# A change to a kernel

A Trainium2 kernel in Tile. Each change is traced through the code before it is run; then its result is given, and at the end why.

## The inputs

From the reference program:

~~~python
D_MODEL = 2048
BATCH = 1
SEQ = 1024
DEPTH = 1
D_MIX = D_MODEL
RWKV_W = D_MIX // 2
HGRN_W = D_MIX - RWKV_W
RWKV_HEAD = 64
RWKV_HEADS = RWKV_W // RWKV_HEAD
HGRN_EXPAND = 128
HGRN_HEADS = HGRN_W // HGRN_EXPAND
HGRN_DV = HGRN_W // HGRN_HEADS
DECAY_LORA = 96
A_LORA = 96
CHUNK = 64
NORM_EPS = 1e-6
LNX_EPS = 64e-5
N_RWKV_COLS = 4 * RWKV_W + DECAY_LORA + A_LORA
N_HGRN_COLS = 4 * HGRN_W
N_IN = N_RWKV_COLS + N_HGRN_COLS
kernel_name = "hymba_rwkv7_hgrn2_layer"
_first_inputs = setup_inputs
_narrow_inputs = setup_inputs
_drawn_inputs = setup_inputs
def setup_inputs(seed: int = 0) -> dict:
    key = jax.random.key(seed)
    ks = jax.random.split(key, 20)
    f32 = jnp.float32
    nrm = lambda k, s, sc: (jax.random.normal(k, s, f32) * sc)
    return {
        "x": nrm(ks[0], (BATCH, SEQ, D_MODEL), 1.0),
        "norm_g": 1.0 + nrm(ks[1], (DEPTH, D_MODEL), 0.02),
        "w_in": nrm(ks[2], (DEPTH, D_MODEL, N_IN), D_MODEL ** -0.5),
        "mu": jax.random.uniform(ks[3], (DEPTH, N_RWKV_COLS), f32, 0.0, 1.0),
        "w0": jax.random.uniform(ks[4], (DEPTH, RWKV_W), f32, -4.0, 0.0),
        "w2": nrm(ks[5], (DEPTH, DECAY_LORA, RWKV_W), 0.1),
        "a0": nrm(ks[6], (DEPTH, RWKV_W), 0.1),
        "a2": nrm(ks[7], (DEPTH, A_LORA, RWKV_W), 0.1),
        "k_k": 0.85 + nrm(ks[8], (DEPTH, RWKV_W), 0.02),
        "k_a": 1.0 + nrm(ks[9], (DEPTH, RWKV_W), 0.02),
        "r_k": nrm(ks[10], (DEPTH, RWKV_HEADS, RWKV_HEAD), 0.1),
        "lnx_w": 1.0 + nrm(ks[11], (DEPTH, RWKV_W), 0.02),
        "lnx_b": nrm(ks[12], (DEPTH, RWKV_W), 0.01),
        "hgrn_norm_g": 1.0 + nrm(ks[13], (DEPTH, HGRN_W), 0.02),
        "lb_param": nrm(ks[14], (DEPTH + 1, HGRN_W), 0.1),
        "w_out": nrm(ks[15], (DEPTH, D_MIX, D_MODEL), D_MIX ** -0.5),
        "final_g": 1.0 + nrm(ks[16], (D_MODEL,), 0.02),
    }
def setup_inputs(seed=0):
    import zlib
    import numpy as np
    out = dict(_first_inputs(seed))
    spreads = {}
    factors = {'a0': 4.554,
     'k_k': 8.0,
     'k_a': 8.0,
     'lnx_w': 8.0,
     'lnx_b': 8.0,
     'hgrn_norm_g': 7.459,
     'final_g': 2.899}
    for name, (base, spread) in spreads.items():
        noise = np.random.default_rng([zlib.crc32(name.encode()), seed]).standard_normal(out[name].shape)
        drawn = base * np.exp(spread * noise) if base else spread * noise
        out[name] = __import__('jax').numpy.asarray(drawn.astype(out[name].dtype))
    for name, factor in factors.items():
        out[name] = (out[name] * factor).astype(out[name].dtype)
    return out
def setup_inputs(seed=0):
    out = dict(_narrow_inputs(seed))
    wider = {'k_k': 11.39,
     'k_a': 3.76,
     'lnx_w': 5.09,
     'lnx_b': 10.34,
     'hgrn_norm_g': 4.25,
     'final_g': 3.26}
    for name, times in wider.items():
        mean = out[name].mean()
        out[name] = (mean + times * (out[name] - mean)).astype(out[name].dtype)
    return out
def setup_inputs(seed=0):
    import zlib
    import numpy as np
    out = dict(_drawn_inputs(seed))
    spreads = {}
    factors = {}
    for name, (base, spread) in spreads.items():
        noise = np.random.default_rng([zlib.crc32(name.encode()), seed]).standard_normal(out[name].shape)
        drawn = base * np.exp(spread * noise) if base else spread * noise
        out[name] = __import__('jax').numpy.asarray(drawn.astype(out[name].dtype))
    for name, factor in factors.items():
        out[name] = (out[name] * factor).astype(out[name].dtype)
    return out
~~~

## The kernel

This version passes the check below.

~~~python
import math
from contextlib import ExitStack
import numpy as np
import concourse.bass as bass
import concourse.tile as tile
from concourse import mybir
F32 = mybir.dt.float32
F32R = mybir.dt.float32r
U8 = mybir.dt.uint8
AF = mybir.ActivationFunctionType
ALU = mybir.AluOpType
AX = mybir.AxisListType
P = 128
T = 1024
D = 2048
W = 1024
HT = 512
NK = D // P
NP = 8
LORA = 96
KS = 8
C0 = math.exp(-0.5)
NORM_EPS = 1e-6
LNX_EPS = 64e-5
R0, K0, V0, G0, WD0, AD0 = 0, W, 2 * W, 3 * W, 4 * W, 4 * W + LORA
HQ0 = 4 * W + 2 * LORA
HF0, HI0, HG0 = HQ0 + W, HQ0 + 2 * W, HQ0 + 3 * W
VMU, VW0, VA0, VKK, VKA, VRK, VLW, VLB, VHN, VLP, VMWD, VMAD, NVEC = (
    0, 32, 40, 48, 56, 64, 72, 80, 88, 96, 112, 113, 114,
)
CID, CBU, CPB, CPK, CBO, CO2, CRS, CIQ, NCST = 0, 128, 256, 512, 768, 896, 898, 1410, 1666
LEVELS = (1, 2, 4, 8, 16, 32)
def shape_constants():
    c = np.zeros((P, NCST), np.float32)
    p = np.arange(P)
    c[:, CID : CID + P] = np.eye(P)
    hs, ss = (p // 32) % 2, 32 * (p // 64) + p % 32
    c[:, CBU : CBU + P] = hs[:, None] == (p // 64)[None, :]
    t = np.arange(64)
    for base, s in ((CPB, ss), (CPK, p % 64)):
        le = s[:, None] <= t[None, :]
        lt = s[:, None] < t[None, :]
        c[:, base : base + 256] = np.concatenate([le, lt, lt, le], axis=1)
    c[:, CBO : CBO + P] = (p // 64)[:, None] == (p // 64)[None, :]
    c[:, CO2 : CO2 + 2] = (p // 64)[:, None] == np.arange(2)[None, :]
    c[:, CRS : CRS + HT] = (np.arange(HT) % 64 != 0)[None, :]
    q = p // 32
    iq = np.arange(8)[None, :, None] + 8 * q[:, None, None] == np.arange(32)[None, None, :]
    c[:, CIQ : CIQ + 256] = iq.reshape(P, 256)
    m = np.zeros((P, P + 64 * len(LEVELS)), np.uint8)
    m[:, :P] = np.eye(P)
    u = np.arange(64)
    for l, b in enumerate(LEVELS):
        lo = 2 * b * (u // b)
        m[:, P + 64 * l : P + 64 * (l + 1)] = (p[:, None] >= lo) & (p[:, None] < lo + b)
    return c, m
class Layer:
    def __init__(self, ctx, tc):
        self.tc, self.nc = tc, tc.nc
        self.cp = ctx.enter_context(tc.tile_pool(name="const", bufs=1))
        self.ps = ctx.enter_context(tc.tile_pool(name="ps", bufs=1, space=bass.MemoryType.PSUM))
        self.dr = ctx.enter_context(tc.tile_pool(name="dr", bufs=1, space=bass.MemoryType.DRAM))
    def constants(self, cst, msk, vecs):
        nc, cp = self.nc, self.cp
        self.cst = cp.tile([P, CIQ], F32, name="cst")
        self.csrc = cst
        self.msk = cp.tile([P, P + 64 * len(LEVELS)], U8, name="msk")
        self.vec = cp.tile([P, NVEC], F32, name="vec")
        nc.sync.dma_start(out=self.vec, in_=vecs)
        nc.sync.dma_start(out=self.cst, in_=cst[:, 0:CIQ])
        nc.sync.dma_start(out=self.msk, in_=msk)
        self.ident = self.cst[:, CID : CID + P]
        self.mhalf = cp.tile([P, 8], F32, name="mhalf")
        nc.vector.memset(self.mhalf, -0.5)
        v = self.vec
        self.omu = cp.tile([P, 34], F32, name="omu")
        nc.vector.tensor_scalar(self.omu[:, 0:32], v[:, VMU : VMU + 32], -1.0, 1.0, op0=ALU.mult, op1=ALU.add)
        nc.vector.tensor_scalar(self.omu[:, 32:34], v[:, VMWD : VMWD + 2], -1.0, 1.0, op0=ALU.mult, op1=ALU.add)
        self.hw0 = cp.tile([P, NP], F32, name="hw0")
        self.ha0 = cp.tile([P, NP], F32, name="ha0")
        self.hka = cp.tile([P, NP], F32, name="hka")
        self.oka = cp.tile([P, NP], F32, name="oka")
        self.hhn = cp.tile([P, NP], F32, name="hhn")
        for dst, off in ((self.hw0, VW0), (self.ha0, VA0), (self.hka, VKA), (self.hhn, VHN)):
            nc.vector.tensor_scalar_mul(dst, v[:, off : off + NP], 0.5)
        nc.vector.tensor_scalar(self.oka, self.hka, -1.0, 1.0, op0=ALU.mult, op1=ALU.add)
        l0, l1 = v[:, VLP : VLP + NP], v[:, VLP + NP : VLP + 2 * NP]
        mx = cp.tile([P, NP], F32, name="lbmx")
        e = cp.tile([P, 2, NP], F32, name="lbe")
        nc.vector.tensor_tensor(mx, l0, l1, op=ALU.max)
        nc.vector.tensor_tensor(e[:, 0, :], l0, mx, op=ALU.subtract)
        nc.vector.tensor_tensor(e[:, 1, :], l1, mx, op=ALU.subtract)
        nc.scalar.activation(e, e, AF.Exp)
        nc.vector.tensor_tensor(mx, e[:, 0, :], e[:, 1, :], op=ALU.add)
        nc.vector.reciprocal(mx, mx)
        lb = cp.tile([P, NP], F32, name="lb")
        nc.vector.tensor_tensor(lb, e[:, 0, :], mx, op=ALU.mult)
        self.fm = cp.tile([P, NP], F32, name="fm")
        self.fc = cp.tile([P, NP], F32, name="fc")
        nc.vector.tensor_scalar(self.fm, lb, -0.5, 0.5, op0=ALU.mult, op1=ALU.add)
        nc.vector.tensor_tensor(self.fc, lb, self.fm, op=ALU.add)
    def scan_state(self, ctx):
        nc = self.nc
        self.sp = ctx.enter_context(self.tc.tile_pool(name="scan", bufs=1))
        sp = self.sp
        self.S = sp.tile([P, NP, P], F32, name="S")
        self.HS = sp.tile([P, NP, P], F32, name="HS")
        self.carry = sp.tile([P, 34], F32, name="carry")
        self.AT = sp.tile([P, 4, P], F32, name="AT")
        self.Ep = sp.tile([P, 8, 65], F32, name="Ep")
        self.Bb = sp.tile([P, 8, P], F32, name="Bb")
        self.Kb = sp.tile([P, 8, P], F32, name="Kb")
        self.Vt = sp.tile([P, 8, P], F32, name="Vt")
        self.TT = sp.tile([P, 8, P], F32, name="TT")
        self.Pb = sp.tile([64, 8, 64], F32, name="Pb")
        self.Xh = sp.tile([64, 8, 64], F32, name="Xh")
        for t in (self.S, self.HS, self.AT, self.Bb, self.Kb, self.Vt, self.TT, self.Pb, self.Xh):
            nc.gpsimd.memset(t, 0.0)
        nc.gpsimd.memset(self.Ep[:, :, 0:1], 1.0)
    def psum(self, tag, bufs):
        return self.ps.tile([P, 512], F32, name=tag, tag=tag, bufs=bufs)
    def pg(self):
        return self.psum("g", 2)
    def pm(self):
        return self.psum("m", 3)
    def pc(self):
        return self.psum("c", 3)
    def tmp(self, name, bufs=1, n=HT, parts=P, tag=None):
        return self.sp.tile([parts, n], F32, name=name, tag=tag or name, bufs=bufs)
    def shifted(self, dst, ps, col, mu, half, rows=P):
        nc = self.nc
        s = self.tmp("shift", 2, HT + 1)
        nc.scalar.activation(s[:rows, 1:], ps[:rows, :], AF.Copy, scale=mu[:rows])
        if half == 0:
            nc.gpsimd.memset(s[:rows, 0:1], 0.0)
            nc.gpsimd.tensor_copy(self.carry[:rows, col : col + 1], s[:rows, HT : HT + 1])
        else:
            nc.gpsimd.tensor_copy(s[:rows, 0:1], self.carry[:rows, col : col + 1])
        nc.vector.scalar_tensor_tensor(
            dst, ps[:rows, :], self.omu[:rows, col : col + 1], s[:rows, 0:HT], op0=ALU.mult, op1=ALU.add
        )
    def rwkv_evac(self, which, i, half, ps):
        nc = self.nc
        mu = self.vec[:, VMU + 8 * which + i : VMU + 8 * which + i + 1]
        t = self.tmp(("r_", "k_", "v_", "g_")[which], (1, 1, 1, 2)[which])
        self.shifted(t, ps, 8 * which + i, mu, half)
        if which == 3:
            th = self.tmp("th", 2)
            nc.scalar.activation(th, t, AF.Tanh, scale=0.5)
            nc.vector.scalar_tensor_tensor(t, th, 1.0, t, op0=ALU.add, op1=ALU.mult)
        return t
    def hgrn_evac(self, which, i, ps):
        nc = self.nc
        if which == 0:
            th = self.tmp("th", 2)
            nc.scalar.activation(th, ps, AF.Tanh, scale=0.5)
            f = self.tmp("hf")
            nc.vector.tensor_scalar(
                f, th, self.fm[:, i : i + 1], self.fc[:, i : i + 1], op0=ALU.mult, op1=ALU.add
            )
            k = self.tmp("hk")
            nc.vector.tensor_scalar(k, f, -1.0, 1.0, op0=ALU.mult, op1=ALU.add)
            return f, k
        if which == 1:
            q = self.sp.tile([P, 4, 192], F32, name="hq", tag="hq")
            nc.scalar.copy(q[:, :, 0:P], ps.rearrange("p (c t) -> p c t", c=4))
            return q
        if which == 2:
            v = self.tmp("hv")
            nc.scalar.copy(v, ps)
            return v
        th = self.tmp("th", 2)
        nc.scalar.activation(th, ps, AF.Tanh, scale=0.5)
        g = self.tmp("hg")
        nc.vector.scalar_tensor_tensor(g, th, 1.0, ps, op0=ALU.add, op1=ALU.mult)
        return g
    def hgrn_scan(self, i, half, f, k, q, v, g, y):
        nc, ident = self.nc, self.ident
        nch = 4
        cs = [slice(c * P, (c + 1) * P) for c in range(nch)]
        pt = self.pm()
        for c in range(nch):
            nc.tensor.transpose(pt[:, cs[c]], v[:, cs[c]], ident)
        vt = self.tmp("hvt")
        nc.scalar.copy(vt, pt)
        qp = self.tmp("hqp")
        nc.vector.tensor_tensor(
            qp.rearrange("p (c t) -> p c t", c=nch), q[:, :, 0:P], f.rearrange("p (c t) -> p c t", c=nch), op=ALU.mult
        )
        nc.scalar.copy(q[:, :, P:192], qp.rearrange("p (c u e) -> p c u e", c=nch, e=2)[:, :, :, 1])
        yield
        yield
        AT = self.AT
        for c0 in (0, 2):
            pl = self.pm()
            plv = pl[:, 0:384].rearrange("p (c n) -> p c n", c=2)
            for c in (0, 1):
                nc.tensor.matmul(plv[:, c, :], lhsT=k[:, cs[c0 + c]], rhs=q[:, c0 + c, :], start=True, stop=True)
            nc.vector.copy_predicated(
                AT[:, c0 : c0 + 2, :], self.msk[:, 0:P].unsqueeze(1).broadcast_to([P, 2, P]), plv[:, :, 0:P]
            )
            nc.vector.copy_predicated(
                AT[:, c0 : c0 + 2, :].rearrange("p c (u e) -> p c u e", e=2)[:, :, :, 1],
                self.msk[:, P : P + 64].unsqueeze(1).broadcast_to([P, 2, 64]),
                plv[:, :, P:192],
            )
            yield
        tot = f
        for l in range(1, 8):
            b = 1 << l
            h = b // 2
            n = HT // b
            tv = tot.rearrange("p (n e) -> p n e", e=2)
            kv = k.rearrange("p (n e j) -> p n e j", e=2, j=h)
            qv = qp.rearrange("p (n e j) -> p n e j", e=2, j=h)
            nc.vector.tensor_tensor(
                kv[:, :, 0, :], kv[:, :, 0, :], tv[:, :, 1:2].broadcast_to([P, n, h]), op=ALU.mult
            )
            nc.vector.tensor_tensor(
                qv[:, :, 1, :], qv[:, :, 1, :], tv[:, :, 0:1].broadcast_to([P, n, h]), op=ALU.mult
            )
            nt = self.sp.tile([P, n], F32, name=f"tot{b}")
            nc.vector.tensor_tensor(nt, tv[:, :, 0], tv[:, :, 1], op=ALU.mult)
            tot = nt
            yield
            yield
            if b == P:
                break
            pl = self.pm()
            rows = P if b < 64 else 64
            for c in range(nch):
                nc.tensor.matmul(
                    pl[:rows, c * 64 : (c + 1) * 64],
                    lhsT=k[:, c * P : c * P + rows],
                    rhs=qp[:, cs[c]].rearrange("p (n e j) -> p n e j", e=2, j=b)[:, :, 1, :],
                    start=True,
                    stop=True,
                )
            if b < 64:
                m = self.msk[:, P + 64 * l : P + 64 * (l + 1)]
                nc.vector.copy_predicated(
                    AT.rearrange("p c (n e j) -> p c n e j", e=2, j=b)[:, :, :, 1, :],
                    m.rearrange("p (n j) -> p n j", j=b).unsqueeze(1).broadcast_to([P, nch, 64 // b, b]),
                    pl[:, 0:256].rearrange("p (c n j) -> p c n j", c=nch, j=b),
                )
            else:
                nc.scalar.copy(AT[0:64, :, 64:P], pl[0:64, 0:256].rearrange("p (c j) -> p c j", c=nch))
            yield
        pk = self.pm()
        for c in range(nch):
            nc.tensor.transpose(pk[:, cs[c]], k[:, cs[c]], ident)
        kt = self.tmp("hkt", tag="hq")
        nc.scalar.copy(kt, pk)
        yield
        yield
        psu = self.pm()
        for c in range(nch):
            nc.tensor.matmul(psu[:, cs[c]], lhsT=kt[:, cs[c]], rhs=vt[:, cs[c]], start=True, stop=True)
        st = self.sp.tile([P, 3, P], F32, name="hst")
        S0 = self.HS[:, i, :]
        s3 = self.sp.tile([P, P], F32, name="hs3")
        states = [S0, st[:, 0, :], st[:, 1, :], st[:, 2, :], s3]
        for c in range(nch):
            nc.vector.scalar_tensor_tensor(
                states[c + 1], states[c], tot[:, c : c + 1], psu[:, cs[c]], op0=ALU.mult, op1=ALU.add
            )
        yield
        yield
        po = self.pm()
        for c in range(nch):
            nc.tensor.matmul(po[:, cs[c]], lhsT=AT[:, c, :], rhs=vt[:, cs[c]], start=True, stop=False)
            nc.tensor.matmul(po[:, cs[c]], lhsT=qp[:, cs[c]], rhs=states[c], start=False, stop=True)
        nc.gpsimd.tensor_copy(S0, s3)
        ss = self.tmp("hss", 1, 8)
        sq = self.tmp("th", 2)
        for c in range(nch):
            nc.scalar.activation(sq[:, cs[c]], po[:, cs[c]], AF.Square, accum_out=ss[:, c : c + 1])
        nc.gpsimd.tensor_scalar(ss[:, 0:nch], ss[:, 0:nch], 1.0 / P, NORM_EPS, op0=ALU.mult, op1=ALU.add)
        nc.gpsimd.tensor_tensor(ss[:, 4 : 4 + nch], ss[:, 0:nch], self.mhalf[:, 0:nch], op=ALU.pow)
        yield
        yield
        yield
        yield
        on = self.tmp("on", tag="hv")
        for c in range(nch):
            nc.scalar.activation(on[:, cs[c]], po[:, cs[c]], AF.Copy, scale=ss[:, 4 + c : 5 + c])
        yield
        yield
        pt = self.pm()
        for c in range(nch):
            nc.tensor.transpose(pt[:, cs[c]], on[:, cs[c]], ident)
        yt = self.tmp("yt", tag="hf")
        nc.vector.scalar_tensor_tensor(yt, pt, self.hhn[:, i : i + 1], g, op0=ALU.mult, op1=ALU.mult)
        nc.sync.dma_start(out=y, in_=yt)
    def rwkv_scan(self, i, half, r, k, v, g, thwd, adm, w2, a2, lsc, xsc, y):
        nc, sp, ident, cst = self.nc, self.sp, self.ident, self.cst
        Ep, Bb, Kb, Vt, TT = self.Ep, self.Bb, self.Kb, self.Vt, self.TT
        col = slice(i * P, (i + 1) * P)
        one = lambda tile_, off=0: tile_[:, off + i : off + i + 1]
        ch = lambda x: x.rearrange("p (c t) -> p c t", t=64)
        wa = sp.tile([LORA, 2, P], F32, name="wa")
        nc.sync.dma_start(out=wa[:, 0, :], in_=w2[:, col])
        nc.sync.dma_start(out=wa[:, 1, :], in_=a2[:, col])
        kk = self.tmp("kk")
        nc.scalar.activation(kk, k, AF.Copy, scale=one(self.vec, VKK))
        ksq = self.tmp("ksq")
        nc.scalar.activation(ksq, kk, AF.Square)
        yield
        yield
        yield
        pz = self.pm()
        nc.tensor.matmul(pz, lhsT=wa[:, 0, :], rhs=thwd, start=True, stop=True)
        thw = self.tmp("th", 2)
        nc.scalar.activation(thw, pz, AF.Tanh, scale=0.5, bias=one(self.hw0))
        nc.vector.tensor_scalar_add(thw, thw, 1.0)
        G = self.tmp("G", tag="km")
        nc.vector.tensor_tensor_scan(G, cst[:, CRS : CRS + HT], thw, initial=0.0, op0=ALU.mult, op1=ALU.add)
        nc.scalar.activation(Ep[:, :, 1:65], ch(G), AF.Exp, scale=-0.5 * C0)
        Em = self.tmp("Em")
        nc.scalar.activation(Em, G, AF.Exp, scale=0.5 * C0)
        yield
        pz = self.pm()
        nc.tensor.matmul(pz, lhsT=wa[:, 1, :], rhs=adm, start=True, stop=True)
        tha = self.tmp("th", 2)
        nc.scalar.activation(tha, pz, AF.Tanh, scale=0.5, bias=one(self.ha0))
        yield
        pn = self.pm()
        for c in range(8):
            nc.tensor.matmul(
                pn[0:64, 2 * c : 2 * c + 2], lhsT=ksq[:, 64 * c : 64 * c + 64], rhs=cst[:, CO2 : CO2 + 2],
                start=True, stop=True,
            )
        D2 = self.tmp("D2", 1, 8)
        for b in (0, 1):
            for h in (0, 1):
                nc.vector.tensor_scalar(
                    D2[64 * b + 32 * h : 64 * b + 32 * h + 32, :],
                    pn[32 * b : 32 * b + 32, h : 16 : 2],
                    1e-24, -2.0, op0=ALU.max, op1=ALU.mult,
                )
        nc.vector.reciprocal(D2, D2)
        yield
        AR = sp.tile([P, 4, 4, 64], F32, name="AR")
        par = lambda x: x.rearrange("p (j e t) -> p j e t", e=2, t=64)
        Ev = Ep.rearrange("p (j e) t -> p j e t", e=2)
        nc.vector.tensor_tensor(AR[:, :, 1:3, :], par(kk), Ev[:, :, :, 0:64], op=ALU.mult)
        yield
        km = self.tmp("km")
        nc.vector.tensor_scalar(km, tha, one(self.hka), one(self.oka), op0=ALU.mult, op1=ALU.add)
        nc.vector.tensor_tensor(km, km, k, op=ALU.mult)
        yield
        ab = k
        nc.vector.scalar_tensor_tensor(ab, tha, 1.0, kk, op0=ALU.add, op1=ALU.mult)
        yield
        for h in (0, 1):
            hp = slice(64 * h, 64 * h + 64)
            nc.vector.tensor_tensor(
                Bb.rearrange("p c (b h t) -> p c b h t", b=2, h=2)[hp, :, :, h, :],
                ab.rearrange("p (c b t) -> p c b t", b=2, t=32)[hp],
                Em.rearrange("p (c b t) -> p c b t", b=2, t=32)[hp],
                op=ALU.mult,
            )
            yield
        nc.vector.tensor_tensor(AR[:, :, 0:4:3, :], par(r), Ev[:, :, :, 1:65], op=ALU.mult)
        yield
        PB = sp.tile([P, 8, P], F32, name="PB")
        PBv = PB.rearrange("p (j e) t -> p j (e t)", e=2)
        for q in (0, 1):
            yield
            pp = self.pm()
            for c in range(4 * q, 4 * q + 4):
                nc.tensor.matmul(
                    pp[:, (c % 4) * P : (c % 4 + 1) * P], lhsT=Bb[:, c, :],
                    rhs=AR[:, c // 2, 2 * (c % 2) : 2 * (c % 2) + 2, :], start=True, stop=True,
                )
            for c in range(4 * q, 4 * q + 4):
                nc.vector.scalar_tensor_tensor(
                    PB[:, c, :], pp[:, (c % 4) * P : (c % 4 + 1) * P], D2[:, c : c + 1],
                    cst[:, CPB + (c % 2) * P : CPB + (c % 2 + 1) * P], op0=ALU.mult, op1=ALU.mult,
                )
        yield
        for b in (0, 1):
            for h in (0, 1):
                rows = slice(64 * b + 32 * h, 64 * b + 32 * h + 32)
                for e in (0, 1):
                    nc.sync.dma_start(
                        out=lsc[b, e::2, h, :, :].rearrange("j s t -> s j t"),
                        in_=PBv[rows, :, 64 + 64 * e + 32 * b : 96 + 64 * e + 32 * b],
                    )
        L = sp.tile([P, 32, 32], F32, name="L")
        for q in range(4):
            nc.sync.dma_start(out=L[32 * q : 32 * q + 32], in_=lsc.rearrange("b c h s t -> (b c h) s t"))
        X = sp.tile([P, 8, 32], F32, name="X")
        nc.sync.dma_start(out=X.rearrange("p j t -> p (j t)"), in_=self.csrc[:, CIQ : CIQ + 256])
        for h in (0, 1):
            hp = slice(64 * h, 64 * h + 64)
            nc.vector.tensor_tensor(Kb[hp, :, 64 * h : 64 * h + 64], ch(km)[hp], ch(Em)[hp], op=ALU.mult)
            yield
        for q in (0, 1):
            pt = self.pm()
            for c in range(4 * q, 4 * q + 4):
                nc.tensor.transpose(pt[0:64, (c % 4) * P : (c % 4 + 1) * P], v[:, 64 * c : 64 * c + 64], ident)
            for h in (0, 1):
                nc.scalar.copy(
                    Vt[64 * h : 64 * h + 64, 4 * q : 4 * q + 4, 64 * h : 64 * h + 64],
                    pt[0:64, :].rearrange("p (c h n) -> p c h n", c=4, h=2)[:, :, h, :],
                )
            yield
        PK = sp.tile([P, 8, P], F32, name="PK")
        for q in (0, 1):
            pp = self.pm()
            for c in range(4 * q, 4 * q + 4):
                nc.tensor.matmul(
                    pp[:, (c % 4) * P : (c % 4 + 1) * P], lhsT=Kb[:, c, :],
                    rhs=AR[:, c // 2, 2 * (c % 2) : 2 * (c % 2) + 2, :], start=True, stop=True,
                )
            nc.vector.tensor_tensor(
                PK[:, 4 * q : 4 * q + 4, :].rearrange("p (j e) t -> p j (e t)", e=2),
                pp.rearrange("p (j x) -> p j x", j=2),
                cst[:, CPK : CPK + 256].unsqueeze(1).broadcast_to([P, 2, 256]),
                op=ALU.mult,
            )
            yield
        rk = self.tmp("ksq")
        nc.vector.scalar_tensor_tensor(rk, km, one(self.vec, VRK), r, op0=ALU.mult, op1=ALU.mult)
        for h in (0, 1):
            for e in (0, 1):
                nc.scalar.copy(
                    self.Pb[32 * h : 32 * h + 32, e::2, 32 * h : 32 * h + 32],
                    PBv[32 * h : 32 * h + 32, :, 96 + 64 * e : 128 + 64 * e],
                )
        yield
        yield
        pb = self.pm()
        nc.tensor.matmul(pb, lhsT=cst[:, CBO : CBO + P], rhs=rk, start=True, stop=True)
        bv = self.tmp("bv", tag="Em")
        nc.vector.tensor_tensor(bv, pb, v, op=ALU.mult)
        nc.scalar.activation(bv, bv, AF.Identity, bias=one(self.vec, VLB))
        yield
        Kt = sp.tile([P, 8, P], F32, name="Kt")
        for q in (0, 1):
            pt = self.pm()
            for c in range(4 * q, 4 * q + 4):
                nc.tensor.transpose(pt[:, (c % 4) * P : (c % 4 + 1) * P], Kb[:, c, :], ident)
            nc.scalar.copy(Kt[:, 4 * q : 4 * q + 4, :], pt.rearrange("p (c n) -> p c n", c=4))
            yield
        nc.gpsimd.memset(L.rearrange("p s t -> p (s t)")[:, 0:1024:33], 1.0)
        for t in range(1, 32):
            w = sp.tile([P, 8, 32], F32, name="Xw")
            nc.vector.tensor_tensor(
                w[:, :, 0 : t + 1], X[:, :, 0 : t + 1],
                L[:, 0 : t + 1, t].unsqueeze(1).broadcast_to([P, 8, t + 1]), op=ALU.mult,
            )
            nc.vector.tensor_reduce(X[:, :, t : t + 1], w[:, :, 0 : t + 1], axis=AX.X, op=ALU.add)
            if t % SUB == SUB - 1:
                yield
        for q in range(4):
            nc.sync.dma_start(
                out=xsc.rearrange("b c h s t -> (b c h) s t")[:, 8 * q : 8 * q + 8, :], in_=X[32 * q : 32 * q + 32]
            )
        Xl = sp.tile([64, 8, 32], F32, name="Xl", tag="X")
        for h in (0, 1):
            nc.sync.dma_start(out=Xl[32 * h : 32 * h + 32], in_=xsc[0, :, h].rearrange("c s t -> s c t"))
            nc.sync.dma_start(
                out=self.Xh[32 * h : 32 * h + 32, :, 32 * h : 32 * h + 32],
                in_=xsc[1, :, h].rearrange("c s t -> s c t"),
            )
        for b in (0, 1):
            for e in (0, 1):
                ab0 = 64 * (1 - e) + 32 * b
                for h in (0, 1):
                    nc.sync.dma_start(
                        out=TT[ab0 : ab0 + 32, e::2, 64 * b + 32 * h : 64 * b + 32 * h + 32],
                        in_=xsc[b, e::2, h].rearrange("c s t -> s c t"),
                    )
        Bt = sp.tile([P, 8, P], F32, name="Bt", tag="L")
        for q in (0, 1):
            pt = self.pm()
            for c in range(4 * q, 4 * q + 4):
                nc.tensor.transpose(pt[:, (c % 4) * P : (c % 4 + 1) * P], Bb[:, c, :], ident)
            for c in range(4 * q, 4 * q + 4):
                nc.scalar.activation(
                    Bt[:, c, :], pt[:, (c % 4) * P : (c % 4 + 1) * P], AF.Copy, scale=D2[:, c : c + 1]
                )
            yield
            yield
        for _ in range(XWAIT):
            yield
        Xt = sp.tile([64, 8, 32], F32, name="Xt", tag="Xw")
        nc.vector.transpose(Xt.rearrange("p c t -> p (c t)"), Xl.rearrange("p c t -> p (c t)"))
        yield
        yield
        p1 = self.pm()
        for c in range(8):
            nc.tensor.matmul(
                p1[0:64, 32 * c : 32 * c + 32], lhsT=self.Pb[:, c, :], rhs=Xt[:, c, :], start=True, stop=True
            )
        Y1 = sp.tile([64, 8, 32], F32, name="Y1", tag="X")
        nc.scalar.copy(Y1, p1[0:64, 0:256].rearrange("p (c t) -> p c t", c=8))
        yield
        yield
        p2 = self.pm()
        for c in range(8):
            nc.tensor.matmul(
                p2[0:32, 64 * c : 64 * c + 64], lhsT=Y1[:, c, :], rhs=self.Xh[:, c, :], start=True, stop=True
            )
        for e in (0, 1):
            nc.scalar.copy(
                TT[64 * (1 - e) : 64 * (1 - e) + 32, e::2, 64:P],
                p2[0:32, :].rearrange("p (j e t) -> p j e t", e=2, t=64)[:, :, e, :],
            )
        yield
        Y = sp.tile([P, 4, P], F32, name="Y", tag="kk")
        S = self.S[:, i, :]
        for c in range(8):
            e = c % 2
            yr = slice(64 * e, 64 * e + 64)
            wc = Ep[:, c, 64:65]
            ps = self.pc()
            nc.tensor.matmul(ps[:, 0:P], lhsT=PK[:, c, :], rhs=Vt[:, c, :], start=True, stop=False)
            nc.tensor.matmul(ps[:, 0:P], lhsT=AR[:, c // 2, 2 * e : 2 * e + 2, :], rhs=S, start=False, stop=True)
            R = sp.tile([P, P], F32, name="R", bufs=2)
            nc.vector.tensor_copy(R, ps[:, 0:P])
            SW = sp.tile([P, P], F32, name="SW", bufs=2)
            nc.scalar.activation(SW, S, AF.Copy, scale=wc)
            yield
            pu = self.pc()
            nc.tensor.matmul(pu[:, 0:P], lhsT=TT[:, c, :], rhs=R, start=True, stop=True)
            U = sp.tile([P, P], F32, name="U", bufs=2)
            nc.vector.tensor_tensor(U, pu[:, 0:P], cst[:, CBU : CBU + P], op=ALU.mult)
            pq = self.pc()
            nc.tensor.matmul(pq[:, 0:P], lhsT=Kt[:, c, :], rhs=Vt[:, c, :], start=True, stop=False)
            yield
            nc.tensor.matmul(pq[:, 0:P], lhsT=Bt[:, c, :], rhs=U, start=False, stop=True)
            nc.vector.scalar_tensor_tensor(S, pq[:, 0:P], wc, SW, op0=ALU.mult, op1=ALU.add)
            nc.tensor.matmul(ps[:, P : 2 * P], lhsT=PB[:, c, :], rhs=U, start=True, stop=True)
            nc.vector.tensor_tensor(Y[yr, c // 2, :], ps[yr, P : 2 * P], R[yr, :], op=ALU.add)
            yield
        Yg = Y.rearrange("p j (h n) -> p (j h) n", h=2)
        st = self.sp.tile([P, 3, 8], F32, name="gn")
        nc.vector.tensor_reduce(st[:, 0, :].unsqueeze(2), Yg, axis=AX.X, op=ALU.add)
        nc.gpsimd.tensor_scalar_mul(st[:, 0, :], st[:, 0, :], 1.0 / 64)
        yield
        yield
        nc.vector.tensor_tensor(Yg, Yg, st[:, 0, :].unsqueeze(2).broadcast_to([P, 8, 64]), op=ALU.subtract)
        sq = self.tmp("th", 2)
        nc.scalar.activation(sq, Y.rearrange("p j n -> p (j n)"), AF.Square)
        yield
        yield
        nc.vector.tensor_reduce(st[:, 1, :].unsqueeze(2), sq.rearrange("p (g n) -> p g n", n=64), axis=AX.X, op=ALU.add)
        nc.gpsimd.tensor_scalar(st[:, 1, :], st[:, 1, :], 1.0 / 64, LNX_EPS, op0=ALU.mult, op1=ALU.add)
        nc.gpsimd.tensor_tensor(st[:, 2, :], st[:, 1, :], self.mhalf, op=ALU.pow)
        yield
        yield
        yield
        nc.vector.tensor_tensor(Yg, Yg, st[:, 2, :].unsqueeze(2).broadcast_to([P, 8, 64]), op=ALU.mult)
        yield
        yield
        pt = self.pm()
        for j in range(4):
            nc.tensor.transpose(pt[:, j * P : (j + 1) * P], Y[:, j, :], ident)
        yt = self.tmp("yt", tag="r_")
        nc.vector.scalar_tensor_tensor(yt, pt, one(self.vec, VLW), bv, op0=ALU.mult, op1=ALU.add)
        nc.vector.scalar_tensor_tensor(yt, yt, 0.5, g, op0=ALU.mult, op1=ALU.mult)
        nc.sync.dma_start(out=y, in_=yt)
    def split(self, hi, lo, src):
        nc = self.nc
        nc.scalar.copy(hi, src)
        nc.vector.tensor_tensor(lo, src, hi.bitcast(F32), op=ALU.subtract)
    def weights(self, blocks):
        self.blocks, self.block, self.edge = blocks, 0, 0
        self.raws, self.parts = [], []
    def feed(self, part):
        nc, wp = self.nc, self.wp
        per, end = NK // KH, len(self.blocks) * (NK // KH)
        ahead = min(part + DAHEAD, max(part, self.edge) + SAHEAD - 1, end)
        while len(self.raws) * (KS // KH) < ahead:
            w, col, n = self.blocks[len(self.raws) // (NK // KS)]
            kb = len(self.raws) % (NK // KS)
            raw = wp.tile([P, KS, P], F32, name="raw", bufs=RAWB)
            nc.sync.dma_start(
                out=raw[:, :, 0:n],
                in_=w[kb * KS * P : (kb + 1) * KS * P, col : col + n].rearrange("(k p) c -> p k c", p=P),
            )
            self.raws.append(raw)
        while len(self.parts) < min(part + SAHEAD, end):
            m = len(self.parts)
            n = self.blocks[m // per][2]
            raw = self.raws[m // (KS // KH)]
            k0 = (m % (KS // KH)) * KH
            hi = wp.tile([P, KH, P], F32R, name="whi", bufs=WB)
            lo = wp.tile([P, KH, P], F32R, name="wlo", bufs=WB)
            self.split(hi[:, :, 0:n], lo[:, :, 0:n], raw[:, k0 : k0 + KH, 0:n])
            self.parts.append((hi, lo))
    def gemm(self, xs, evac):
        nc = self.nc
        n = self.blocks[self.block][2]
        ps = self.pg()
        for m in range(NK // KH):
            part = self.block * (NK // KH) + m
            self.feed(part)
            hi, lo = self.parts[part]
            for k in range(KH):
                kk = m * KH + k
                x = xs[kk]
                nc.tensor.matmul(ps[0:n, :], lhsT=hi[:, k, 0:n], rhs=x[:, 0, :], start=kk == 0, stop=False)
                nc.tensor.matmul(ps[0:n, :], lhsT=hi[:, k, 0:n], rhs=x[:, 1, :], start=False, stop=False)
                nc.tensor.matmul(ps[0:n, :], lhsT=lo[:, k, 0:n], rhs=x[:, 0, :], start=False, stop=kk == NK - 1)
                if kk == EVAC and self.evac:
                    self.evac()
                    self.evac = None
                self.step()
        self.block += 1
        if self.evac:
            self.evac()
        self.evac = lambda: evac(ps)
    def step(self):
        for s in list(self.scans):
            if next(s, self) is self:
                self.scans.remove(s)
    def rstd(self, ss, n, count):
        nc = self.nc
        nc.gpsimd.tensor_scalar(ss, ss, 1.0 / count, NORM_EPS, op0=ALU.mult, op1=ALU.add)
        nc.gpsimd.tensor_tensor(ss, ss, self.mhalf[:, 0:n], op=ALU.pow)
    def x_slots(self):
        return [self.xp.tile([P, 2, HT], F32R, name="xs", tag="xs", bufs=NK) for _ in range(NK)]
    def prep(self, x, ng, half):
        nc, wp = self.nc, self.wp
        xv = x[half * HT : (half + 1) * HT, :].rearrange("(a p) d -> p a d", p=P)
        ss = self.cp.tile([P, 2, 4], F32, name="xss", bufs=2)
        for a in range(4):
            for b in range(2):
                xr = wp.tile([P, KS * P], F32, name="raw", tag="raw", bufs=RAWB)
                nc.sync.dma_start(out=xr, in_=xv[:, a, b * KS * P : (b + 1) * KS * P])
                nc.scalar.activation(xr, xr, AF.Square, accum_out=ss[:, b, a : a + 1])
                self.step()
        rs = self.cp.tile([P, 4], F32, name="xrs", bufs=2)
        nc.gpsimd.tensor_tensor(rs, ss[:, 0, :], ss[:, 1, :], op=ALU.add)
        self.rstd(rs, 4, D)
        xs = self.x_slots()
        for k2 in range(NK // 2):
            xr = wp.tile([P, 4, 2 * P], F32, name="raw", tag="raw", bufs=RAWB)
            nc.sync.dma_start(out=xr, in_=xv[:, :, k2 * 2 * P : (k2 + 1) * 2 * P])
            nc.vector.tensor_tensor(xr, xr, rs.unsqueeze(2).broadcast_to([P, 4, 2 * P]), op=ALU.mult)
            for j in range(2):
                k = 2 * k2 + j
                pt = self.pm()
                for a in range(4):
                    nc.tensor.transpose(pt[:, a * P : (a + 1) * P], xr[:, a, j * P : (j + 1) * P], self.ident)
                g = ng[:, k : k + 1]
                nc.scalar.activation(xs[k][:, 0, :], pt, AF.Copy, scale=g)
                nc.vector.scalar_tensor_tensor(
                    xs[k][:, 1, :], pt, g, xs[k][:, 0, :].bitcast(F32), op0=ALU.mult, op1=ALU.subtract
                )
                self.step()
        return xs
    def mixed(self, ysc, half):
        nc, wp = self.nc, self.wp
        xs = self.x_slots()
        for k2 in range(NK // 2):
            yr = wp.tile([P, 2, HT], F32, name="raw", tag="raw", bufs=RAWB)
            nc.sync.dma_start(
                out=yr, in_=ysc[2 * k2 : 2 * k2 + 2, :, half * HT : (half + 1) * HT].rearrange("k p t -> p k t")
            )
            for j in range(2):
                self.split(xs[2 * k2 + j][:, 0, :], xs[2 * k2 + j][:, 1, :], yr[:, j, :])
        return xs
    def out_evac(self, op, h, ss, fg, j, ps):
        nc = self.nc
        ot = op.tile([P, HT], F32, name="ot", bufs=2)
        nc.scalar.copy(ot, ps)
        def rest():
            yield
            yield
            pt = self.pm()
            for a in range(4):
                nc.tensor.transpose(pt[:, a * P : (a + 1) * P], ot[:, a * P : (a + 1) * P], self.ident)
            hv = h[:, :, j * P : (j + 1) * P]
            nc.vector.tensor_tensor(hv, hv, pt.rearrange("p (a c) -> p a c", a=4), op=ALU.add)
            if j % 4 == 3:
                yield
                for a in range(4):
                    sq = op.tile([P, HT], F32, name="sq", bufs=2)
                    hc = h[:, a, (j - 3) * P : (j + 1) * P]
                    nc.scalar.activation(sq, hc, AF.Square, accum_out=ss[:, j // 4, a : a + 1])
                    nc.vector.tensor_tensor(hc, hc, fg[:, (j - 3) * P : (j + 1) * P], op=ALU.mult)
                    yield
        self.scans.append(rest())
    def out_proj(self, op, x, xs, fg, out, half):
        nc = self.nc
        rows = slice(half * HT, (half + 1) * HT)
        h = op.tile([P, 4, D], F32, name="h")
        nc.sync.dma_start(out=h, in_=x[rows, :].rearrange("(a p) d -> p a d", p=P))
        ss = op.tile([P, 4, 4], F32, name="hss")
        for j in range(NK):
            self.gemm(xs, lambda ps, j=j: self.out_evac(op, h, ss, fg, j, ps))
        def finish():
            rs = op.tile([P, 4], F32, name="hrs")
            nc.vector.tensor_reduce(rs.unsqueeze(2), ss.rearrange("p j a -> p a j"), axis=AX.X, op=ALU.add)
            self.rstd(rs, 4, D)
            yield
            for a in range(4):
                if a % 2:
                    nc.scalar.activation(h[:, a, :], h[:, a, :], AF.Copy, scale=rs[:, a : a + 1])
                else:
                    nc.vector.tensor_scalar_mul(h[:, a, :], h[:, a, :], rs[:, a : a + 1])
                nc.sync.dma_start(out=out[rows, :][a * P : (a + 1) * P, :], in_=h[:, a, :])
                yield
        self.after = finish()
RAWB = 3
WB = 4
KH = 4
DAHEAD = 8
SAHEAD = 4
EVAC = 1
SUB = 3
XWAIT = 4
def layer_kernel(tc, x, w_in, w2, a2, w_out, final_g, ng, vecs, cst, msk, out):
    nc = tc.nc
    with ExitStack() as ctx:
        ctx.enter_context(tc.manual_schedule())
        L = Layer(ctx, tc)
        L.xp = ctx.enter_context(tc.tile_pool(name="xs", bufs=1))
        L.wp = ctx.enter_context(tc.tile_pool(name="w", bufs=1))
        L.scans, L.evac = [], None
        ngt = L.cp.tile([P, NK], F32, name="ngt")
        nc.sync.dma_start(out=ngt, in_=ng)
        L.constants(cst, msk, vecs)
        ysc = L.dr.tile([NK, P, T], F32, name="ysc")
        half_blocks = [(w_in, WD0, LORA), (w_in, AD0, LORA)]
        for i in range(NP):
            half_blocks += [(w_in, o + i * P, P) for o in (K0, R0, V0, G0, HF0, HQ0, HI0, HG0)]
        L.weights(2 * half_blocks + 2 * [(w_out, j * P, P) for j in range(NK)])
        with ExitStack() as sctx:
            L.scan_state(sctx)
            for half in (0, 1):
                xs = L.prep(x, ngt, half)
                L.edge = (half + 1) * len(half_blocks) * (NK // KH)
                cols = slice(half * HT, (half + 1) * HT)
                lora = {}
                def wd(ps):
                    lora["w"] = L.tmp("thwd", 1, HT, LORA)
                    L.shifted(lora["w"], ps, 32, L.vec[:, VMWD : VMWD + 1], half, LORA)
                    nc.scalar.activation(lora["w"], lora["w"], AF.Tanh)
                def ad(ps):
                    lora["a"] = L.tmp("adm", 1, HT, LORA)
                    L.shifted(lora["a"], ps, 33, L.vec[:, VMAD : VMAD + 1], half, LORA)
                L.gemm(xs, wd)
                L.gemm(xs, ad)
                for i in range(NP):
                    got = {}
                    def rwkv(ps, which, i=i, got=got):
                        got[which] = L.rwkv_evac(which, i, half, ps)
                        if which == 3:
                            lsc = L.dr.tile([2, 8, 2, 32, 32], F32, name="lsc", bufs=2)
                            xsc = L.dr.tile([2, 8, 2, 32, 32], F32, name="xsc", bufs=2)
                            L.scans.append(
                                L.rwkv_scan(
                                    i, half, got[0], got[1], got[2], got[3], lora["w"], lora["a"],
                                    w2, a2, lsc, xsc, ysc[i, :, cols],
                                )
                            )
                    for which in (1, 0, 2, 3):
                        L.gemm(xs, lambda ps, which=which, rwkv=rwkv: rwkv(ps, which))
                    hgot = {}
                    def hgrn(ps, which, i=i, got=hgot):
                        got[which] = L.hgrn_evac(which, i, ps)
                        if which == 3:
                            L.scans.append(
                                L.hgrn_scan(i, half, *got[0], got[1], got[2], got[3], ysc[NP + i, :, cols])
                            )
                    for which in (0, 1, 2, 3):
                        L.gemm(xs, lambda ps, which=which, hgrn=hgrn: hgrn(ps, which))
                L.evac()
                L.evac = None
            xs = L.mixed(ysc, 0)
            L.edge += NK * (NK // KH)
            while L.scans:
                L.step()
        with tc.tile_pool(name="op", bufs=1) as op:
            fg = op.tile([P, D], F32, name="fg")
            nc.sync.dma_start(out=fg, in_=final_g.partition_broadcast(P))
            for half in (0, 1):
                if half:
                    xs = L.mixed(ysc, half)
                    L.edge += NK * (NK // KH)
                L.out_proj(op, x, xs, fg, out, half)
                L.evac()
                L.evac = None
                while L.scans:
                    L.step()
                for _ in L.after:
                    pass
def pack(blocks):
    cols = []
    for b in blocks:
        b = np.asarray(b).reshape(-1)
        if b.size == LORA:
            b = np.concatenate([b, np.zeros(P - LORA, b.dtype)])
        cols.append(b.reshape(-1, P).T)
    return np.ascontiguousarray(np.concatenate(cols, axis=1))
def kernel(x, norm_g, w_in, mu, w0, w2, a0, a2, k_k, k_a, r_k, lnx_w, lnx_b, hgrn_norm_g, lb_param, w_out, final_g):
    import concourse.bacc as bacc
    from concourse.bass_utils import run_bass_kernel_spmd
    mu = np.asarray(mu).reshape(-1)
    vecs = pack(
        [mu[: 4 * W], w0, a0, k_k, k_a, r_k, lnx_w, lnx_b, hgrn_norm_g, lb_param, mu[4 * W : 4 * W + LORA], mu[4 * W + LORA :]]
    )
    cst, msk = shape_constants()
    ins = {
        "x": np.asarray(x).reshape(T, D),
        "w_in": np.asarray(w_in).reshape(D, -1),
        "w2": np.asarray(w2).reshape(LORA, W),
        "a2": np.asarray(a2).reshape(LORA, W),
        "w_out": np.asarray(w_out).reshape(D, D),
        "final_g": np.asarray(final_g),
        "ng": pack([norm_g]),
        "vecs": vecs,
        "cst": cst,
        "msk": msk,
    }
    ins = {n: np.ascontiguousarray(a) for n, a in ins.items()}
    nc = bacc.Bacc("TRN2", target_bir_lowering=False, num_devices=1)
    aps = [nc.dram_tensor(f"in_{n}", a.shape, mybir.dt.from_np(a.dtype), kind="ExternalInput").ap() for n, a in ins.items()]
    aps.append(nc.dram_tensor("out", (T, D), F32, kind="ExternalOutput").ap())
    with tile.TileContext(nc) as tc:
        layer_kernel(tc, *aps)
    r = run_bass_kernel_spmd(nc, [{f"in_{n}": a for n, a in ins.items()}], core_ids=[0])
    return r.results[0]["out"].reshape(1, T, D)
~~~

## The check

Each version is built for the chip and then run in the instruction-level simulator with its race detector on. The run must end, and the outputs must be finite and agree with the reference within bounds. A version can fail by a data race, a semaphore race, a deadlock, NaN or inf, wrong values, a read of memory that it has not written, or a refusal by the build. The simulator fills memory that was never written with NaN and refuses most reads of bytes that still belong to an earlier tile. Tile gives a tile its slot at its first write; tiles of one tag take their slots in the order in which the code first writes them, while other ready work may be reordered; a deadlock over slots is found when the kernel is built.

## Change 1, to the kernel above

~~~diff
--- before.py
+++ after.py
@@ -713,8 +713,8 @@
 DAHEAD = 8
 SAHEAD = 4
 EVAC = 1
-SUB = 3
-XWAIT = 4
+SUB = 2
+XWAIT = 14
 def layer_kernel(tc, x, w_in, w2, a2, w_out, final_g, ng, vecs, cst, msk, out):
     nc = tc.nc
     with ExitStack() as ctx:
~~~

### Trace

1. The diff has one hunk with two constants. `SUB = 3` becomes `SUB = 2`, which sets how often the loop `for t in range(1, 32)` in `rwkv_scan` yields. `XWAIT = 4` becomes `XWAIT = 14`, the count of bare yields before `Xt`. No shape, index, bank or pool size changes. What moves is the place of every later instruction of `rwkv_scan` relative to the gemm stream and its evacuations.

2. SUB. The line is `if t % SUB == SUB - 1: yield`. With 3 it yields at t = 2, 5, ..., 29, which is 10 times. With 2 it yields at t = 1, 3, ..., 31, which is 16 times. The arithmetic on X, w and L is the same in either case. This adds 6 yields.

3. XWAIT. `for _ in range(XWAIT): yield` gives 14 instead of 4, adding 10. The total growth is 16 yields.

4. Yields of `rwkv_scan` in order, new version:
 - 3 after ksq, 1 after Em, 1 after tha, 1 after D2, 1 after AR, 1 after km, 1 after ab: 9.
 - Bb 2, second AR 1, PB loop 2, one more 1: 15.
 - Kb 2, Vt 2, PK 2: 21. Pb copies 2, bv 1, Kt 2: 26.
 - X loop 16: 42. Bt 4: 46. XWAIT 14: 60. Xt 2, Y1 2, p2 1: 65.
 - Eight chunks at 3: 89. Group norm 2, 2, 3, 2: 98.

 The final code, with `yt = self.tmp("yt", tag="r_")`, therefore runs on call 99. In the old version it ran on call 83.

5. When do those calls occur? `gemm` calls `self.step()` 16 times per block, and at `kk == EVAC` (1) it runs the previous block's evacuation before that step. The scan for pair i is appended by G0's evacuation, at kk = 1 of the HF0 block. Calls finished by the end of each block: HF0 15, HQ0 31, HI0 47, HG0 63, K0 of pair i+1 79, R0 95. In V0, kk = 0 makes 96.

6. Do two scans overlap and clobber Bb, Ep or TT? The next scan is appended at kk = 1 of the next HF0, 128 calls after the first. 99 is less than 128, so the shared state is safe. That suspicion closes.

7. Do the next pair's evacuations meet tiles of the running scan? K0's evacuation comes after 80 calls and takes tag `k_`. The last use of k (as `ab`) is in the Bb loop near call 11, so it is free. V0's evacuation comes after 112 calls, beyond the scan's end. `g_` has two slots, and its next evacuation is later still.

8. R0's evacuation for pair i+1 runs at kk = 1 of the V0 block, after 96 calls. It does `t = self.tmp("r_", 1)`, and `shifted` writes it with `scalar_tensor_tensor`. The previous r was last read by rk near call 22, so this new tile gets the single slot of tag `r_`.

9. Call 97 follows on that same step, 98 at kk = 2, and 99 at kk = 3. Call 99 writes `yt` of pair i, also of tag `r_` with `bufs=1`. In code order the first writes are r(i), r(i+1), yt(i). In the old version yt came at call 83, ahead of call 96, so the order was r(i), yt(i), r(i+1).

10. What frees the slot for yt(i)? Only the last read of r(i+1), which is `AR[:, :, 0:4:3, :]` with `par(r)` and then `rk`, both in scan i+1. That scan is appended only at the next HF0 block, well after yt(i) in the code. yt(i) is a VectorE instruction, and both reads are VectorE instructions behind it. The Trainium skill's PSUM page gives the VectorE queue as strict FIFO. The kernel enters `tc.manual_schedule()`, so its emission order is presumably kept. yt(i) then waits for instructions queued behind itself.

11. Could reordering rescue it? yt(i) also holds bv(i), of tag `Em`, and the next `Em` on ScalarE needs that slot. In scan i+1 the tanh for `tha` follows Em on ScalarE, km needs tha, and rk needs km. In queue order this closes a second link of the same cycle.

12. Is the case met on every run? For half 0, i = 0, the next pair's R0 follows exactly as counted, so the first pair already meets it. No data value matters.

13. Weighing: values and space are unchanged and the shared state is not overlapped. The slot order on tag `r_` inverts, however, by three steps. The forecast is a deadlock over slots, found when the kernel is built, before any simulated result.

Verdict before the run: it deadlocks (chance of passing: 4 in 100).

### Result

The version deadlocked.

~~~text
DeadlockException: Deadlock detected!
Tile yt_1810 (needed by I-1811, InstTensorScalarPtr from kernel.py::563) is waiting for a slot of tag 'r_' of pool 'scan' (bufs=1); all of that tag's slots are held by r__1787.
If the tiles on a line above must be live at the same time, raise bufs= for their tag or give some of them another tag.
  line 826, in kernel: with tile.TileContext(nc) as tc:
~~~

## Trying a fix

Steps 9 and 10 found it: yt_1810, pair i's output tile, waits for the one slot of tag `r_`, held by r__1787, the next pair's r. The XWAIT line tips the order. A repair can give `yt` another slot; `ksq` is idle from `rk` until the next scan.

~~~diff
--- before.py
+++ after.py
@@ -560,5 +560,5 @@
         for j in range(4):
             nc.tensor.transpose(pt[:, j * P : (j + 1) * P], Y[:, j, :], ident)
-        yt = self.tmp("yt", tag="r_")
+        yt = self.tmp("yt", tag="ksq")
         nc.vector.scalar_tensor_tensor(yt, pt, one(self.vec, VLW), bv, op0=ALU.mult, op1=ALU.add)
         nc.vector.scalar_tensor_tensor(yt, yt, 0.5, g, op0=ALU.mult, op1=ALU.mult)
~~~

In tag `ksq` the first writes become ksq(i), rk(i), yt(i), ksq(i+1), at calls 1, about 22, 99 and 129, and each tile's last use is emitted before the next write. The shape is the same, so no space is added. The remaining risk is another crossing that the first hid: on `th`, both scans write `sq` near call 92 or 93, but two slots hold them, and `po` leaves two of the three `m` slots. Passing is likely. Chance of passing: 92 in 100.

The patched version passed the check.

The pass confirms that yt in tag `ksq` closes the slot cycle and exposes no second fault; the patched version was not run on a chip. It cures the fault for the check and keeps both constants. "The XWAIT line tips the order" is false: alone it gives call 93, and `SUB` alone 89; both are needed to pass the evacuation after call 96. The next `ksq` now waits for the output DMA; tag `km` is likewise free.

## Why change 1 failed

The deciding rule is from the section on the check: tiles of one tag take their slots in the order of first write, and `bufs=1` gives one. Under `tc.manual_schedule()`, a tile written second cannot use a slot that only a later instruction on the same engine frees. With the old constants `yt` came at call 83, ahead of the R0 evacuation that follows call 96, so the next pair's r waited only for `yt`, whose last use, the output DMA, was already in the code.

On a chip. The build stops while the instructions are being ordered, so no program exists and nothing reaches a chip.

The trace in hindsight. The forecast of a deadlock was right, and steps 8 to 10 decided it. The recount agrees: 16 added yields, 98 in all, and the next scan appended after call 128. Step 10 rested on a guess about the builder, "its emission order is presumably kept"; the message agrees with the wait that the step derived. The second link in step 11, through tag `Em`, is not named by the message, and the passing run does not test it, so it stays open. The doubt of step 6 about overlapping scans is closed by 99 against 128, and the patched version passed with that spacing.

To carry over. When a change adds yields to a generator interleaved with other work, recount the call at which each tag shared with that work is written late, and compare it with the call at which the other work first writes the same tag. With more than one slot, ask whether the tiles written just before can fill all the slots while their last uses lie further on in the code.
